# A change to a kernel

A Trainium2 kernel in raw Bass. Each change is traced through the code before it is run; then its result is given, and at the end why.

## The inputs

From the reference program:

~~~python
D_MODEL = 1024
BATCH = 1
SEQ = 1024
DEPTH = 1
DEC_BATCH = 1
DEC_SEQ = 64
PAST_LEN = 512
CHUNK = 64
D_MIX = D_MODEL
D_SSM = D_MIX // 2
D_CONV = D_MIX - D_SSM
SSM_GROUP = 16
N_SSM_GROUPS = D_SSM // SSM_GROUP
SSM_STATE = 64
CONV_WIDTH = 3
CONV_HEADS = 8
D_PROJ = D_SSM + 3 * D_CONV
N_EXPERTS = 64
TOP_K = 6
N_EXPERT_GROUPS = 8
TOPK_GROUPS = 4
D_EXPERT = 256
D_SHARED = D_EXPERT
ROUTED_SCALE = 2.5
MOE_BLOCK = 128
DEEPNORM_ALPHA = (2.0 * DEPTH) ** 0.25
DEEPNORM_BETA = (8.0 * DEPTH) ** -0.25
LN_EPS = 1e-5
RMS_EPS = 1e-6
kernel_name = 'hybrid_s5_shortconv_moe_stream'
~~~

The reference program's inputs, by name, type and shape:

~~~text
x_prompt: float32 [1, 1024, 1024]
x_sample: float32 [1, 64, 1024]
state_ssm_re: float32 [1, 1, 32, 64]
state_ssm_im: float32 [1, 1, 32, 64]
cache_conv: float32 [1, 1, 2, 512]
ln_in_g: float32 [1024]
ln_in_b: float32 [1024]
w_in: float32 [1, 1024, 2048]
lam_re: float32 [1, 32, 64]
lam_im: float32 [1, 32, 64]
log_dt: float32 [1, 32]
ssm_b_re: float32 [1, 32, 64, 16]
ssm_b_im: float32 [1, 32, 64, 16]
ssm_c_re: float32 [1, 32, 16, 64]
ssm_c_im: float32 [1, 32, 16, 64]
ssm_d: float32 [1, 512]
w_glu: float32 [1, 512, 512]
b_glu: float32 [1, 512]
conv_w: float32 [1, 3, 512]
beta_ssm: float32 [1, 512]
beta_conv: float32 [1, 512]
w_out: float32 [1, 1024, 1024]
ln1_g: float32 [1, 1024]
ln1_b: float32 [1, 1024]
w_router: float32 [1, 1024, 64]
router_bias: float32 [1, 64]
w_gate: float32 [1, 64, 1024, 256]
w_up: float32 [1, 64, 1024, 256]
w_down: float32 [1, 64, 256, 1024]
ws_gate: float32 [1, 1024, 256]
ws_up: float32 [1, 1024, 256]
ws_down: float32 [1, 256, 1024]
ln2_g: float32 [1, 1024]
ln2_b: float32 [1, 1024]
~~~

## The kernel

This version passes the check below. Parts that the changes do not touch are left out, as marked.

~~~python
from contextlib import ExitStack
import numpy as np
import concourse.bass as bass
from concourse import mybir
ALU = mybir.AluOpType
ACT = mybir.ActivationFunctionType
F32 = mybir.dt.float32
F32R = mybir.dt.float32r
I32 = mybir.dt.int32
BF16 = mybir.dt.bfloat16
P = 128
D = 1024
# ... lines 13 to 16 left out
N_TILES = (N_TOK + P - 1) // P
LAST_ROWS = N_TOK - (N_TILES - 1) * P
ROWS = N_TILES * P
D_HALF = 512
KH = D_HALF // P
GROUPS = 32
GC = 16
STATE = 64
GT = P // GC
T = 8
NK = N_TOK // T
NKP = N_PROMPT // T
# ... lines 29 to 32 left out
D_EXP = 256
ROUTED_SCALE = 2.5
SLOT_SETS = N_TILES + 1
CW = 384
# ... lines 37 to 50 left out
    def link(ins, sem=own):
        count[sem] = count.get(sem, 0) + 1
        ins.then_inc(sem, 1)
        eng.wait_ge(sem, count[sem])
# ... lines 55 to 59 left out
class Pools:
# ... lines 61 to 63 left out
    def sb(self, name, shape, dt=F32):
        return self.ctx.enter_context(self.nc.sbuf_tensor(f"{self.stage}_{name}", shape, dt))
    def ps(self, name, shape, dt=F32):
        return self.ctx.enter_context(self.nc.psum_tensor(f"{self.stage}_{name}", shape, dt))
    def sem(self, name):
        self.sems.append(self.nc.alloc_semaphore(f"{self.stage}_{name}"))
        return self.sems[-1]
    def clear(self):
        if self.sems:
            self.nc.clear_and_free_semaphores(self.sems)
            self.nc.all_engine_barrier()
def trunk_stage(nc, io, keep, co):
    with ExitStack() as ctx:
        m = Pools(nc, ctx, "trunk")
        x = m.sb("x", [P, N_TILES, D])
# ... lines 79 to 86 stand in the diff
        rows = m.sb("rows", [GROUPS, 5, P])
        ldt = m.sb("ldt", [GROUPS, 1])
        crow = m.sb("crow", [P, KH, P])
        crow_sw = m.sb("crow_sw", [P, KH, P])
        par = m.sb("par", [P, 5, GROUPS])
        t = m.sb("t", [P, 12, GROUPS])
        ang = m.sb("ang", [P, 2, GROUPS])
# ... lines 94 to 106 stand in the diff
        s_dt, s_arg, s_mag, s_ang, s_sin, s_bsw = (m.sem(n) for n in ("dt", "arg", "mag", "ang", "sin", "bsw"))
        s_v, s_g = m.sem("v"), m.sem("g")
        block = ctx.enter_context(nc.Block())
        def dup(dst, src, order):
            return [(dst[:, 64 * h:64 * h + 64], src[w]) for h, w in enumerate(order)]
        @block.sync
        def _(sp):
            h0 = (io.state_ssm_re[0, 0], io.state_ssm_im[0, 0])
            lr = (io.lam_re[0],) * 2
            li = (io.lam_im[0],) * 2
            for k, (src, order) in enumerate((
                    (lr, (0, 1)), (li, (0, 1)), (h0, (0, 1)), (h0, (1, 0)))):
                slot = (0, 1, 3, 4)[k]
                for dst, s in dup(rows[:, slot, :], src, order):
                    sp.dma_start(dst, s).then_inc(s_par, 16)
            with nc.allow_non_contiguous_dma(reason="a column of step sizes"):
                sp.dma_start(ldt[:, :], io.log_dt.rearrange("a g -> g a")).then_inc(s_par, 16)
            for i in range(N_TILES - 1):
                sp.dma_start(x[:, i, :], io.x_prompt[0, i * P:(i + 1) * P, :]).then_inc(s_x[i], 16)
            sp.dma_start(x[0:LAST_ROWS, N_TILES - 1, :], io.x_sample[0]).then_inc(s_x[N_TILES - 1], 16)
# ... lines 127 to 132 left out
        def _(act):
            act.dma_start(bs[0:64, :, :], io.ssm_b_re[0].rearrange("g p c -> p g c")).then_inc(s_b, 16)
            act.dma_start(bs[64:128, :, :], io.ssm_b_im[0].rearrange("g p c -> p g c")).then_inc(s_b, 16)
            act.dma_start(lng[:, :], io.ln_in_g.partition_broadcast(P)).then_inc(s_ln, 16)
            act.dma_start(lnb[:, :], io.ln_in_b.partition_broadcast(P)).then_inc(s_ln, 16)
# ... lines 138 to 140 left out
            act.dma_start(crow[:, :, 64:128], c_im).then_inc(s_c, 16)
            act.dma_start(crow_sw[:, :, 0:64], c_im).then_inc(s_c, 16)
            act.dma_start(crow_sw[:, :, 64:128], c_re).then_inc(s_c, 16)
            act.wait_ge(s_parc, 1)
            act.activation(t[:, 0, :], par[:, 2, :], ACT.Exp).then_inc(s_dt, 1)
            act.wait_ge(s_arg, 1)
# ... lines 147 to 160 stand in the diff
                act.mul(scaled[:, i % 2, :], x[:, i, :], ALPHA).then_inc(s_scaled, 1)
                for half in range(2):
                    n = 2 * i + half
                    act.wait_ge(s_tr, n + 1)
# ... lines 165 to 170 stand in the diff
            link(pool.memset(x[64:128, N_TILES - 1, :], 0.0))
            link(pool.memset(ones_sq[:, :], 1.0))
            link(pool.affine_select(out=keep.ident[:, :], in_=ones_sq[:, :], compare_op=ALU.is_equal, fill=0.0,
                                    base=0, pattern=[[-1, P]], channel_multiplier=1))
            link(pool.memset(eps[:, :], LN_EPS))
            link(pool.memset(co.sign[64:128, :], -1.0))
            pool.memset(co.sign[0:64, :], 1.0).then_inc(s_const, 1)
            pool.wait_ge(s_const, 1)
            for i in range(N_TILES):
                pool.wait_ge(s_gain, i + 1)
                if i == 0:
                    pool.wait_ge(s_ln, 32)
                pool.tensor_tensor(x[:, i, :], x[:, i, :], lnb[:, :], ALU.add).then_inc(s_h, 1)
        @block.tensor
        def _(pe):
            pe.wait_ge(s_const, 1)
            pe.wait_ge(s_rows, 1)
            for k in range(5):
                tr = pe.transpose(pso[:, 0, k * GROUPS:(k + 1) * GROUPS], rows[:, k, :],
                                  keep.ident[0:GROUPS, 0:GROUPS])
            tr.then_inc(s_part, 1)
            pe.wait_ge(s_c, 64)
            for v, src in enumerate((crow, crow_sw)):
                if v:
                    pe.wait_ge(s_crd, 1)
                for k in range(KH):
                    tr = pe.transpose(pso[:, 1, k * P:(k + 1) * P], src[:, k, :], keep.ident[:, :])
                tr.then_inc(s_part, 1)
            for i in range(N_TILES):
                pe.wait_ge(s_h, i + 1)
                for half in range(2):
                    n = 2 * i + half
                    if n >= 4:
                        pe.wait_ge(s_ev, n - 3)
                    for k in range(4):
                        c = (4 * half + k) * P
                        tr = pe.transpose(pst[:, n % 4, k, :], x[:, i, c:c + P], keep.ident[:, :])
                    tr.then_inc(s_tr, 1)
        @block.vector
        def _(v):
            link = chain(v, s_v)
            tt, ts, stt = v.tensor_tensor, v.tensor_scalar, v.scalar_tensor_tensor
            def cmul(outr, outi, ar, ai, br, bi, tmp):
                tt(tmp[0], ar, br, ALU.mult)
                tt(tmp[1], ai, bi, ALU.mult)
                tt(tmp[2], ar, bi, ALU.mult)
                link(tt(tmp[3], ai, br, ALU.mult))
                tt(outr, tmp[0], tmp[1], ALU.subtract)
                link(tt(outi, tmp[2], tmp[3], ALU.add))
            v.wait_ge(s_par, 16 * 9)
            link(v.tensor_copy(rows[:, 2, :], ldt[:, 0:1].to_broadcast([GROUPS, P])))
            v.sem_inc(s_rows, 1)
            v.wait_ge(s_part, 1)
            v.tensor_copy(par[:, :, :], pso[:, 0, 0:5 * GROUPS].rearrange("p (a g) -> p a g", a=5)).then_inc(s_parc, 1)
            v.wait_ge(s_parc, 1)
# ... lines 226 to 230 left out
            for k in range(2):
                n = t[:, 6 + k, :]
                link(ts(n, th, float(1 / (2 * np.pi)), 0.25 * k, ALU.mult, ALU.add))
                link(ts(n, n, ROUND, None, ALU.add))
                link(ts(n, n, ROUND, None, ALU.subtract))
                link(stt(out=ang[:, k, :], in0=n, scalar=-TWO_PI_HI, in1=th, op0=ALU.mult, op1=ALU.add))
                link(stt(out=ang[:, k, :], in0=n, scalar=-TWO_PI_MID, in1=ang[:, k, :], op0=ALU.mult, op1=ALU.add))
                link(stt(out=ang[:, k, :], in0=n, scalar=-TWO_PI_LO, in1=ang[:, k, :], op0=ALU.mult, op1=ALU.add))
                if k:
                    link(ts(ang[:, k, :], ang[:, k, :], float(np.pi / 2), None, ALU.add))
                link(ts(ang[:, k, :], ang[:, k, :], PI_BELOW, -PI_BELOW, ALU.min, ALU.max))
# ... lines 242 to 244 left out
            sin, cos, mag = t[:, 4, :], t[:, 5, :], t[:, 2, :]
            tmp = [t[:, k, :] for k in (8, 9, 10, 11)]
            def unit(c, s):
                tt(tmp[0], c, c, ALU.mult)
                link(tt(tmp[1], s, s, ALU.mult))
                link(tt(tmp[2], tmp[0], tmp[1], ALU.add))
# ... lines 251 to 267 stand in the diff
            link(tt(tmp[1], li, li, ALU.mult))
# ... lines 269 to 274 stand in the diff
            link(tt(tmp[3], ar1, li, ALU.mult))
            tt(tmp[0], tmp[0], tmp[1], ALU.add)
            link(tt(tmp[2], tmp[3], tmp[2], ALU.subtract))
# ... lines 278 to 289 stand in the diff
            qrb, nqb = bc(qr, 2, GC), bc(nqi, 2, GC)
# ... lines 291 to 338 stand in the diff
        RING = 3
        hT = keep.hT
        gT, ycT = keep.gT[:, :, 0:N_TOK], keep.ycT[:, :, 0:N_TOK]
        win = m.sb("win", [P, RING, KD, P])
        v_sb = m.sb("v", [P, N_TOK])
# ... lines 344 to 356 left out
        dd = m.sb("dd", [GC, GROUPS, GC])
        t1, t2 = m.sb("t1", [P, GT * (T + 1) * GC]), m.sb("t2", [P, GT * (T + 1) * GC])
        cos, sin, dec = (m.sb(n, [P, GT, NK]) for n in ("cos", "sin", "dec"))
        q1, q2 = m.sb("q1", [P, GT * NKP // 2]), m.sb("q2", [P, GT * NKP // 2])
# ... lines 361 to 363 left out
        fin = m.sb("fin", [P, 2, 2, GROUPS])
        swap = m.sb("swap", [P, P])
        fo = m.sb("fo", [GROUPS, 2, P])
        proj = m.ps("proj", [P, 3, 512])
        sb = m.ps("ssm", [P, 4, 512])
        misc = m.ps("misc", [P, 512])
        s_w = [m.sem(f"w{i}") for i in range(RING)]
        s_small, s_const = m.sem("small"), m.sem("const")
# ... lines 372 to 455 left out
        def _(act):
            n = 0
            for kind, c in order:
                if kind in ("u", "v", "gb"):
                    for (lo, ln) in TOK_CHUNKS:
                        i = first[(kind, c)] + TOK_CHUNKS.index((lo, ln))
                        act.wait_ge(s_proj, i + 1)
                        src = proj[:, i % 3, 0:ln]
                        if kind == "u":
                            dst = gT[:, c, :].rearrange("p (s k) -> p k s", s=T)[:, lo // T:(lo + ln) // T, :]
                            src = src.rearrange("p (k s) -> p k s", s=T)
                        elif kind == "v":
                            dst = v_sb[:, lo:lo + ln]
                            if c and lo == 0:
                                act.wait_ge(s_cv, c)
                        else:
                            dst = gb[:, lo:lo + ln]
                            if c and lo == 0:
                                act.wait_ge(s_conv, c)
                        act.activation(dst, src, ACT.Copy).then_inc(s_pact, 1)
                if kind == "S":
                    if c:
                        act.wait_ge(s_bu, 3 * c)
                    for h in range(2):
                        act.wait_ge(s_bpt, 2 * c + h + 1)
                        src = sb[:, h, :].rearrange("p (g q) -> p g q", g=4)
                        act.activation(bt[:, 4 * h:4 * h + 4, :], src, ACT.Copy).then_inc(s_bt, 1)
                        act.activation(btsw[:, 4 * h:4 * h + 4, 0:64], src[:, :, 64:128], ACT.Copy).then_inc(s_bt, 1)
                        act.activation(btsw[:, 4 * h:4 * h + 4, 64:128], src[:, :, 0:64], ACT.Copy).then_inc(s_bt, 1)
                if kind == "Y":
                    if c:
                        act.wait_ge(s_yout, 16 * T * c)
                    for j, (g0, gn) in enumerate(TRIPLES):
                        act.wait_ge(s_y, 3 * c + j + 1)
                        act.activation(y[:, g0:g0 + gn, :], sb[:, j, 0:gn * NK].rearrange("p (g k) -> p g k", g=gn),
                                       ACT.Copy).then_inc(s_yev, 1)
# ... lines 492 to 497 stand in the diff
            link(pool.memset(hs[:, :, 0:1], 0.0))
            link(pool.memset(hs[:, :, NKP:NKP + 1], 0.0))
            link(pool.memset(swap[:, :], 0.0))
            link(pool.affine_select(out=swap[:, :], in_=swap[:, :], compare_op=ALU.not_equal, fill=-1.0,
                                    base=-64, pattern=[[-1, P]], channel_multiplier=1))
# ... lines 503 to 505 left out
            pool.tensor_tensor(dd[:, :, :], dd[:, :, :], bc(keep.ident[0:GC, 0:GC], 1, GROUPS),
                               ALU.mult).then_inc(s_const, 1)
            pool.wait_ge(s_const, 1)
            for c in range(KH):
# ... lines 510 to 512 left out
                link(pool.memset(cos[:, :, 0:1], 1.0))
                link(pool.memset(sin[:, :, 0:1], 0.0))
                for lvl in range(7):
                    n = 1 << lvl
                    er, ei = bc(co.er[:, gs, lvl], 2, n), bc(co.eis[:, gs, lvl], 2, n)
                    a, b = (t[:, 0:GT * n].rearrange("p (g k) -> p g k", g=GT) for t in (q1, q2))
                    link(pool.tensor_tensor(a, cos[:, :, 0:n], er, ALU.mult))
                    link(pool.tensor_tensor(b, sin[:, :, 0:n], ei, ALU.mult))
                    link(pool.tensor_tensor(cos[:, :, n:2 * n], a, b, ALU.subtract))
                    link(pool.tensor_tensor(a, sin[:, :, 0:n], er, ALU.mult))
                    link(pool.tensor_tensor(b, cos[:, :, 0:n], ei, ALU.mult))
                    link(pool.tensor_tensor(sin[:, :, n:2 * n], a, b, ALU.add))
                link(pool.tensor_copy(cos[:, :, NKP:NK], cos[:, :, 0:NK - NKP]))
                link(pool.tensor_copy(sin[:, :, NKP:NK], sin[:, :, 0:NK - NKP]))
                link(pool.tensor_copy(dec[:, :, :], bc(co.decay[:, gs], 2, NK)))
# ... lines 528 to 530 left out
            with nc.allow_non_contiguous_dma(reason="a few columns"):
                for c in range(KH):
                    pool.wait_ge(s_cv, c + 1)
                    for dst, col in ((io.out_conv_p, N_PROMPT), (io.out_conv_s, N_TOK + 2)):
# ... lines 535 to 538 left out
        def _(pe):
            pn = 0
            for kind, c in order:
# ... lines 542 to 552 left out
                if kind == "S":
# ... lines 554 to 556 left out
                    for h in range(2):
                        for q in range(4):
                            tr = pe.transpose(sb[:, h, q * P:(q + 1) * P], bp[:, 4 * h + q, :], keep.ident[:, :])
                        tr.then_inc(s_bpt, 1)
# ... lines 561 to 597 left out
        def _(v):
            link = chain(v, s_v)
            tt, ts, stt = v.tensor_tensor, v.tensor_scalar, v.scalar_tensor_tensor
            v.wait_ge(s_small, 16 * 6)
            def coefficients(c):
# ... lines 603 to 624 left out
                v.wait_ge(s_const, 1)
# ... lines 626 to 633 left out
            def scan(c):
# ... lines 635 to 651 left out
                if c == 0:
                    v.wait_ge(s_const, 1)
# ... lines 654 to 677 left out
            def conv(c):
                v.wait_ge(s_const, 1)
# ... lines 680 to 697 left out
            v.tensor_copy(fo[:, :, :].rearrange("p a b -> p (a b)"), misc[0:GROUPS, 0:2 * P]).then_inc(s_finc, 2)
# ... lines 699 to 706 left out
        w.eps = m.sb("eps", [P, 2])
# ... lines 708 to 710 left out
def gate_stage(nc, io, keep, w):
    with ExitStack() as ctx:
# ... lines 713 to 719 left out
        sq = m.sb("sq", [P, 2, CW])
# ... lines 721 to 728 left out
        s_const, s_g, s_v = m.sem("const"), m.sem("gch"), m.sem("vch")
        s_gelu, s_glu, s_sig, s_mix, s_sq, s_added = (m.sem(n) for n in ("gelu", "glu", "sig", "mix", "sq", "added"))
# ... lines 731 to 736 left out
        PIECES = [("out", k) for k in range(KD)] + [("rt", 0)] + [("in", k) for k in range(KD // 2)] + [("dn", 0), ("dn", 1)]
# ... lines 738 to 753 left out
        def _(sp):
# ... lines 755 to 760 left out
            for j, (kind, k) in enumerate(PIECES):
# ... lines 762 to 767 left out
                if kind == "in":
                    for half, src in enumerate((io.ws_gate, io.ws_up)):
                        src = src[0].rearrange("(k p) n -> p k n", p=P)[:, 2 * k:2 * k + 2, :]
                        sp.dma_start(at[:, :, D_EXP * half:D_EXP * (half + 1)], src).then_inc(s_raw[j % 3], 16)
# ... lines 772 to 776 left out
        def _(act):
            act.wait_ge(s_const, 1)
# ... lines 779 to 783 left out
            def square(n):
# ... lines 785 to 789 left out
                dst = ssq[:, 0, lo:lo + ln] if mo == 0 else sq[:, n % 2, 0:ln]
                act.activation(dst, gT[:, mo, lo:lo + ln], ACT.Square).then_inc(s_sq, 1)
            def high(j):
                at, hi, _ = place(j)
                act.wait_ge(s_raw[j % 3], 16 * loads(j))
                scale = beta[:, j:j + 1] if PIECES[j][0] == "out" else 1.0
                act.activation(hi, at, ACT.Copy, scale=scale).then_inc(s_high, 1)
            for n, (ch, mo) in enumerate(glu):
# ... lines 798 to 801 left out
                act.activation(sig[:, n % 2, 0:ln], pl[:, n % 4, 0:ln], ACT.Sigmoid,
                               bias=bglu[:, mo:mo + 1]).then_inc(s_sig, 1)
# ... lines 804 to 809 left out
            act.activation(w.rr[:, :, :].rearrange("p a b -> p (a b)"), pm[:, 0:2 * N_TILES], ACT.Sqrt,
                           bias=w.eps[:, 0:1], scale=1.0 / D_HALF).then_inc(s_rt, 1)
        @block.gpsimd
        def _(pool):
# ... lines 814 to 819 left out
            pool.memset(w.eps[:, 1:2], LN_EPS).then_inc(s_const, 1)
# ... lines 821 to 828 left out
            for j in range(KD, len(PIECES)):
                at, hi, lo = place(j)
                pool.wait_ge(s_high, j + 1)
                pool.tensor_tensor(lo, at, hi.bitcast(F32), ALU.subtract).then_inc(s_low_pool, 1)
# ... lines 833 to 859 left out
        def _(v):
            link = chain(v, s_v)
            tt, stt = v.tensor_tensor, v.scalar_tensor_tensor
            v.wait_ge(s_const, 1)
            v.wait_ge(s_gelu, KH)
            def add_square(n):
# ... lines 866 to 868 left out
                if mo:
                    if n >= 2:
                        v.wait_ge(s_added, added(n - 1))
                    tt(ssq[:, 0, lo:lo + ln], ssq[:, 0, lo:lo + ln], sq[:, n % 2, 0:ln], ALU.add).then_inc(s_added, 1)
            def low(j):
                at, hi, lo = place(j)
                v.wait_ge(s_high, j + 1)
                stt(out=lo, in0=at, scalar=beta[:, j:j + 1], in1=hi.bitcast(F32), op0=ALU.mult,
                    op1=ALU.subtract).then_inc(s_low_dve, 1)
# ... lines 878 to 889 left out
def project_stage(nc, io, keep, w):
    with ExitStack() as ctx:
        m = Pools(nc, ctx, "proj")
        gT, ycT = keep.gT, keep.ycT
        lng, lnb = m.sb("lng", [P, D]), m.sb("lnb", [P, D])
# ... lines 895 to 898 left out
        stats = m.sb("stats", [P, 2, 6])
        mv = m.sb("mv", [P, 2])
        rs = m.sb("rs", [P, 2])
        sg = m.sb("sg", [P, D_EXP])
# ... lines 903 to 908 left out
        s_ln, s_v = m.sem("ln"), m.sem("vch")
        s_res, s_tok, s_acc = m.sem("res"), [m.sem(f"tok{k}") for k in range(3)], [
            m.sem(f"acc{k}") for k in range(3)]
        s_inh, s_inl, s_po, s_z, s_zd, s_std, s_rstd, s_nm, s_gain, s_x = (
            m.sem(n) for n in ("inh", "inl", "po", "z", "zd", "std", "rstd", "nm", "gain", "x"))
        s_tr, s_xh, s_xl, s_rl, s_lg, s_pg, s_silu, s_hid, s_ht, s_hh, s_hl, s_pd, s_ao = (
            m.sem(n) for n in ("tr", "xh", "xl", "rl", "lg", "pg", "silu", "hid", "ht", "hh", "hl", "pd", "ao"))
# ... lines 916 to 918 left out
        def _(sp):
            sp.dma_start(res[:, :], io.resid[0:P, :]).then_inc(s_res, 16)
            sp.dma_start(lng[:, :], io.ln1_g[0].partition_broadcast(P)).then_inc(s_ln, 16)
            sp.dma_start(lnb[:, :], io.ln1_b[0].partition_broadcast(P)).then_inc(s_ln, 16)
# ... lines 923 to 926 left out
        def _(act):
# ... lines 928 to 946 left out
            def normalise(i):
                act.wait_ge(s_zd, i + 1)
                act.activation(rs[:, 0:1], mv[:, 1:2], ACT.Sqrt, bias=w.eps[:, 1:2]).then_inc(s_std, 1)
                act.wait_ge(s_rstd, i + 1)
                act.activation(x[:, i % 3, :], x[:, i % 3, :], ACT.Identity, bias=rs[:, 1:2],
                               scale=rs[:, 0:1]).then_inc(s_nm, 1)
            def silu(i):
# ... lines 954 to 958 left out
                act.activation(sg[:, :], pg[:, 0:D_EXP], ACT.Silu).then_inc(s_silu, 1)
# ... lines 960 to 972 left out
        def _(pool):
            pool.wait_ge(s_ln, 32)
            for i in steps:
                if i < N_TILES:
                    pool.wait_ge(s_gain, i + 1)
                    pool.tensor_tensor(x[:, i % 3, :], x[:, i % 3, :], lnb[:, :], ALU.add).then_inc(s_x, 1)
                    pool.wait_ge(s_x, i + 1)
# ... lines 980 to 988 left out
        def _(pe):
# ... lines 990 to 1006 left out
            def turn_hid(i):
# ... lines 1008 to 1010 left out
                for k in range(2):
                    tr = pe.transpose(pm[:, 128 + k * P:128 + (k + 1) * P], hid[:, k * P:(k + 1) * P], keep.ident[:, :])
                tr.then_inc(s_ht, 1)
            def turn_x(i):
                pe.wait_ge(s_x, i + 1)
                for h in range(2):
                    if i >= 2:
                        pe.wait_ge(s_ao, 2 * (i - 2) + h + 1)
                    for k in range(4):
                        tr = pe.transpose(pt[:, h, k * P:(k + 1) * P], x[:, i % 3, (4 * h + k) * P:(4 * h + k + 1) * P],
                                          keep.ident[:, :])
                    tr.then_inc(s_tr, 1)
# ... lines 1023 to 1052 left out
        def _(v):
            link = chain(v, s_v)
            tt, stt = v.tensor_tensor, v.scalar_tensor_tensor
            def in_low(i):
                for part, src in enumerate((gT, ycT)):
                    ks = slice(KH * part, KH * (part + 1))
                    v.wait_ge(s_inh, 2 * i + part + 1)
# ... lines 1060 to 1075 left out
            def norm(i):
                link(v.bn_aggr(mv[:, :], stats[:, :, :]), s_zd)
                v.wait_ge(s_std, i + 1)
# ... lines 1079 to 1082 left out
                if i == 0:
                    v.wait_ge(s_ln, 32)
                tt(x[:, i % 3, :], x[:, i % 3, :], lng[:, :], ALU.mult).then_inc(s_gain, 1)
            def hid_low(i):
                v.wait_ge(s_hh, i + 1)
                tt(hid_l[:, :, :], pm[:, 128:384].rearrange("p (k t) -> p k t", k=2), hid_h[:, :, :].bitcast(F32),
                   ALU.subtract).then_inc(s_hl, 1)
# ... lines 1090 to 1124 left out
def routing_stage(nc, io, keep, rt):
    with ExitStack() as ctx:
        m = Pools(nc, ctx, "route")
        NT, NE, NG = N_TILES, N_EXP, N_EGRP
        bias = m.sb("bias", [P, NE])
# ... lines 1130 to 1160 left out
        ps = m.ps("ps", [P, 4, 512])
        pt = m.ps("pt", [P, 512])
        s_bias, s_const, s_g, s_v = m.sem("bias"), m.sem("const"), m.sem("gch"), m.sem("vch")
# ... lines 1164 to 1167 left out
        def _(sp):
            sp.dma_start(bias[:, :], io.router_bias[0].partition_broadcast(P)).then_inc(s_bias, 16)
# ... lines 1170 to 1173 left out
        def _(pool):
# ... lines 1175 to 1194 left out
            pool.memset(rt.tab[:, :, :], 0).then_inc(s_const, 1)
        @block.tensor
        def _(pe):
# ... lines 1198 to 1206 left out
            pe.transpose(pt[0:1, P:2 * P], jo[:, 0:1], keep.ident[:, :]).then_inc(s_t, 1)
        @block.vector
        def _(v):
            link = chain(v, s_v)
            tt, ts, stt = v.tensor_tensor, v.tensor_scalar, v.scalar_tensor_tensor
            v.wait_ge(s_bias, 16)
            v.wait_ge(s_sig, 1)
            v.wait_ge(s_const, 1)
# ... lines 1215 to 1254 left out
            src = wt
            for k in range(3):
                link(v.tensor_copy(rt.parts[:, :, :, k], src[:, :, :]))
                if k < 2:
                    link(tt(rest[:, :, :], src[:, :, :], rt.parts[:, :, :, k], ALU.subtract))
                    src = rest
# ... lines 1261 to 1303 left out
def expert_stage(nc, io, keep, rt):
    with ExitStack() as ctx:
# ... lines 1306 to 1312 left out
        tmp = m.sb("tmp", [P, 2])
# ... lines 1314 to 1317 left out
        sg = m.sb("sg", [P, 2, D_EXP])
# ... lines 1319 to 1326 left out
        up_done, down_done, x_turned, info_done, hid_turned = (m.sem(n) for n in ("gu", "dn", "tr", "im", "ht"))
# ... lines 1328 to 1359 left out
        def _(sp):
            def gate_up(e, par, until):
# ... lines 1362 to 1364 left out
                for half, src, sem in ((0, w_g, gate_in), (1, w_u, up_in)):
                    wait(sp, sem, e * 16)
                    sp.sem_inc(sp_go, 1)
                    src = src[e:e + 1] if isinstance(e, int) else src[bass.ds(e, 1)]
                    sp.dma_start(raw_up[:, par, :, D_EXP * half:D_EXP * (half + 1)],
                                 src.rearrange("a p k n -> (a p) k n")).then_inc(sem, 16)
            def down(e, par, until):
# ... lines 1372 to 1376 left out
                src = w_d[e:e + 1] if isinstance(e, int) else w_d[bass.ds(e, 1)]
                sp.dma_start(raw_dn[:, par, :, :], src.rearrange("a p k n -> (a p) k n")).then_inc(down_in, 16)
# ... lines 1379 to 1387 left out
        def _(act):
# ... lines 1389 to 1407 left out
            def silu(n, par):
                wait(act, up_done, n + 1)
                wait(act, hid_done, n - 1)
                act.activation(sg[:, par, :], p_gu[:, par, 0:D_EXP], ACT.Silu).then_inc(silu_done, 1)
# ... lines 1412 to 1441 left out
        def _(pool):
# ... lines 1443 to 1459 left out
            def up_low(n, par):
# ... lines 1461 to 1463 left out
                pool.tensor_tensor(up_l[:, par, DVE_K:, :],
                                   raw_up[:, bass.ds(slot, 1), DVE_K:, :].rearrange("p a k n -> p (a k) n"),
                                   up_h[:, par, DVE_K:, :].bitcast(F32), ALU.subtract).then_inc(up_l_pool, 1)
            def down_low(n, par):
# ... lines 1468 to 1470 left out
                pool.tensor_tensor(dn_l[:, par, 1, :],
                                   raw_dn[:, bass.ds(slot, 1), 1, :].rearrange("p a n -> p (a n)"),
                                   dn_h[:, par, 1, :].bitcast(F32), ALU.subtract).then_inc(dn_l_pool, 1)
# ... lines 1474 to 1493 left out
        def _(pe):
# ... lines 1495 to 1518 left out
            def turn_x(n, par):
                wait(pe, gathered[par], dma_count(n, par))
                wait(pe, xl_done, n)
                for k in range(KD):
                    tr = pe.transpose(p_tr[:, k // 4, (k % 4) * P:(k % 4 + 1) * P], xg[:, par, k * P:(k + 1) * P],
                                      keep.ident[:, :])
                tr.then_inc(x_turned, 1)
# ... lines 1526 to 1532 left out
            def turn_hid(n, par):
                wait(pe, hid_done, n + 1)
                wait(pe, hidl_done, n)
                for k in range(2):
                    tr = pe.transpose(p_ht[:, k * P:(k + 1) * P], hid[:, par, k * P:(k + 1) * P], keep.ident[:, :])
                tr.then_inc(hid_turned, 1)
# ... lines 1539 to 1553 left out
        def _(v):
            tt, ts, stt = v.tensor_tensor, v.tensor_scalar, v.scalar_tensor_tensor
# ... lines 1556 to 1564 left out
                def link(ins):
                    count[0] += 1
                    ins.then_inc(s_v, 1)
                    v.wait_ge(s_v, n * LINKS + count[0])
# ... lines 1569 to 1589 left out
            def up_low(n, par):
                slot = entry(v, 2, n, 1)
                wait(v, up_h_done, n * 2 + 1)
                tt(up_l[:, par, 0:DVE_K, :], raw_up[:, bass.ds(slot, 1), 0:DVE_K, :].rearrange("p a k n -> p (a k) n"),
                   up_h[:, par, 0:DVE_K, :].bitcast(F32), ALU.subtract).then_inc(up_l_dve, 1)
            def down_low(n, par):
                slot = entry(v, 2, n, 1)
                wait(v, dn_h_done, n * 2 + 1)
                tt(dn_l[:, par, 0, :], raw_dn[:, bass.ds(slot, 1), 0, :].rearrange("p a n -> p (a n)"),
                   dn_h[:, par, 0, :].bitcast(F32), ALU.subtract).then_inc(dn_l_dve, 1)
# ... lines 1600 to 1610 left out
            def hid_low(n, par):
                wait(v, hidh_done, n + 1)
                tt(hid_l[:, par, :, :], p_ht[:, 0:2 * P].rearrange("p (k t) -> p k t", k=2),
                   hid_h[:, par, :, :].bitcast(F32), ALU.subtract).then_inc(hidl_done, 1)
# ... lines 1615 to 1636 left out
def final_stage(nc, io, keep):
    with ExitStack() as ctx:
        m = Pools(nc, ctx, "final")
        x = m.sb("x", [P, N_TILES, D])
        lng, lnb = m.sb("lng", [P, D]), m.sb("lnb", [P, D])
        stats = m.sb("stats", [P, N_TILES, 2, 6])
        mv = m.sb("mv", [P, N_TILES, 2])
        rs = m.sb("rs", [P, N_TILES, 2])
        eps = m.sb("eps", [P, 1])
        s_x = [m.sem(f"x{i}") for i in range(N_TILES)]
        s_ln, s_eps, s_stat, s_std, s_rs, s_nm, s_gain, s_y, s_out, s_v = (
            m.sem(n) for n in ("ln", "eps", "stat", "std", "rs", "nm", "gain", "y", "out", "vch"))
        block = ctx.enter_context(nc.Block())
        @block.sync
        def _(sp):
            for i in range(N_TILES):
                sp.dma_start(x[:, i, :], io.acc[i * P:(i + 1) * P, :]).then_inc(s_x[i], 16)
# ... lines 1654 to 1661 left out
        def _(pool):
            pool.memset(eps[:, :], LN_EPS).then_inc(s_eps, 1)
            pool.wait_ge(s_ln, 32)
            for i in range(N_TILES):
                pool.wait_ge(s_gain, i + 1)
                pool.tensor_tensor(x[:, i, :], x[:, i, :], lnb[:, :], ALU.add).then_inc(s_y, 1)
        @block.scalar
        def _(act):
            act.dma_start(lng[:, :], io.ln2_g[0].partition_broadcast(P)).then_inc(s_ln, 16)
            act.dma_start(lnb[:, :], io.ln2_b[0].partition_broadcast(P)).then_inc(s_ln, 16)
            act.wait_ge(s_eps, 1)
            for i in range(N_TILES):
                act.wait_ge(s_stat, i + 1)
                act.activation(rs[:, i, 0:1], mv[:, i, 1:2], ACT.Sqrt, bias=eps[:, 0:1]).then_inc(s_std, 1)
                act.wait_ge(s_rs, i + 1)
                act.activation(x[:, i, :], x[:, i, :], ACT.Identity, bias=rs[:, i, 1:2],
                               scale=rs[:, i, 0:1]).then_inc(s_nm, 1)
        @block.vector
        def _(v):
            link = chain(v, s_v)
            def scale(i):
                v.wait_ge(s_std, i + 1)
                link(v.reciprocal(rs[:, i, 0:1], rs[:, i, 0:1]))
                v.scalar_tensor_tensor(out=rs[:, i, 1:2], in0=mv[:, i, 0:1], scalar=-1.0, in1=rs[:, i, 0:1],
                                       op0=ALU.mult, op1=ALU.mult).then_inc(s_rs, 1)
            def gain(i):
                v.wait_ge(s_nm, i + 1)
                if i == 0:
                    v.wait_ge(s_ln, 32)
                v.tensor_tensor(x[:, i, :], x[:, i, :], lng[:, :], ALU.mult).then_inc(s_gain, 1)
            for i in range(N_TILES):
                v.wait_ge(s_x[i], 16)
                v.bn_stats(stats[:, i, 0, :], x[:, i, 0:512])
                link(v.bn_stats(stats[:, i, 1, :], x[:, i, 512:]))
                v.bn_aggr(mv[:, i, :], stats[:, i, :, :]).then_inc(s_stat, 1)
# ... lines 1697 to 1700 left out
def build(nc, args):
# ... lines 1702 to 1723 left out
    with ExitStack() as ctx:
        m = Pools(nc, ctx, "keep")
        keep = Names()
        keep.ident = m.sb("ident", [P, P])
        keep.scores = m.sb("scores", [P, N_TILES, N_EXP])
        with ExitStack() as half:
# ... lines 1730 to 1732 left out
            with ExitStack() as first:
# ... lines 1734 to 1736 left out
                co.sign = f.sb("sign", [P, 1])
                co.pr = f.sb("pr", [P, GROUPS, T + 1])
                co.pi = f.sb("pi", [P, GROUPS, T + 1])
                co.prs = f.sb("prs", [P, GROUPS, T + 1])
                co.npi = f.sb("npi", [P, GROUPS, T + 1])
                co.nsi = f.sb("nsi", [P, GROUPS, T + 1])
                co.bb = f.sb("bb", [P, GROUPS, GC])
                co.bbsw = f.sb("bbsw", [P, GROUPS, GC])
                co.cs = f.sb("cs", [P, KH * P])
                co.csw = f.sb("csw", [P, KH * P])
                co.h0 = f.sb("h0", [P, GROUPS])
# ... lines 1748 to 1753 stand in the diff
            output_stage(nc, io, keep)
        with ExitStack() as moe:
            r = Pools(nc, moe, "rt")
            rt = Names()
            rt.slot = r.sb("slot", [P, P * SLOT_SETS])
            rt.dummy = r.sb("dummy", [P, 1])
# ... lines 1760 to 1791 left out
~~~

## The check

Each version is built for the chip and then run in the instruction-level simulator with its race detector on. The run must end, and the outputs must be finite and agree with the reference within bounds. A version can fail by a data race, a semaphore race, a deadlock, NaN or inf, wrong values, a read of memory that it has not written, or a refusal by the build. The simulator fills memory that was never written with NaN and refuses most reads of bytes that still belong to an earlier tile. The race detector takes semaphore waits and drains, with what follows from them, as order. Queue order serves between TensorE's matmuls and transposes, except in the row-tile case below; on another engine it does not order a compute instruction's write after an earlier compute instruction's read, whatever the distance. It also counts as data races, when nothing orders them, two engines on one PSUM bank and 32-partition quadrant, reads included; two matmuls from different row tiles of one tiling mode into one bank and quadrant; and two Pool instructions in which different Q7 cores both read or both write the same 16 partitions, the cores being counted from each operand's start partition. A wait on an engine's compute instruction covers its earlier compute instructions. Most reads of SBUF or PSUM bytes last written under another tensor's name are refused, padding included.

## Change 1, to the kernel above

~~~diff
--- before.py
+++ after.py
@@ -79,8 +79,7 @@
         lng, lnb = m.sb("lng", [P, D]), m.sb("lnb", [P, D])
         stats = m.sb("stats", [P, N_TILES, 2, 6])
         mv = m.sb("mv", [P, N_TILES, 2])
-        rstd = m.sb("rstd", [P, N_TILES])
-        nmr = m.sb("nmr", [P, N_TILES])
+        rs = m.sb("rs", [P, N_TILES, 2])
         scaled = m.sb("scaled", [P, 2, D])
         eps = m.sb("eps", [P, 1])
         ones_sq = m.sb("ones_sq", [P, P])
@@ -94,13 +93,12 @@
         tb = m.sb("tb", [P, 2, GROUPS, GC])
         bs = m.sb("bs", [P, GROUPS, GC])
         bsw = m.sb("bsw", [P, GROUPS, GC])
-        sq = m.sb("sq", [P, 3, GROUPS])
         pst = m.ps("pst", [P, 4, 4, P])
         pso = m.ps("pso", [P, 2, 512])
         s_x = [m.sem(f"x{i}") for i in range(N_TILES)]
         s_ln, s_par, s_b, s_c = m.sem("ln"), m.sem("par"), m.sem("b"), m.sem("c")
         s_const, s_pool = m.sem("const"), m.sem("pool")
-        s_stat, s_std, s_rstd = m.sem("stat"), m.sem("std"), m.sem("rstd")
+        s_stat, s_std, s_rs = m.sem("stat"), m.sem("std"), m.sem("rs")
         s_norm, s_gain, s_h, s_tr, s_ev = m.sem("norm"), m.sem("gain"), m.sem("h"), m.sem("tr"), m.sem("ev")
         s_scaled, s_hp = m.sem("scaled"), [m.sem("hp0"), m.sem("hp1")]
         s_rows, s_part, s_parc, s_crd = m.sem("rows"), m.sem("part"), m.sem("parc"), m.sem("crd")
@@ -147,14 +145,8 @@
             act.activation(t[:, 2, :], t[:, 1, :], ACT.Exp).then_inc(s_mag, 1)
             act.wait_ge(s_ang, 1)
             act.activation(t[:, 4:6, :], ang[:, :, :], ACT.Sin).then_inc(s_sin, 1)
-            act.wait_ge(s_stat, 1)
             act.wait_ge(s_const, 1)
-            act.activation(rstd[:, :], mv[:, :, 1], ACT.Sqrt, bias=eps[:, 0:1]).then_inc(s_std, 1)
-            act.wait_ge(s_rstd, 1)
-            for i in range(N_TILES):
-                act.activation(x[:, i, :], x[:, i, :], ACT.Identity, bias=nmr[:, i:i + 1],
-                               scale=rstd[:, i:i + 1]).then_inc(s_norm, 1)
-            for i in range(N_TILES):
+            def turned(i):
                 act.wait_ge(s_h, i + 1)
                 if i >= 2:
                     act.wait_ge(s_hp[i % 2], 16 * (i // 2))
@@ -165,6 +157,16 @@
                     w = P if i < N_TILES - 1 else LAST_ROWS
                     act.activation(keep.hT[:, 4 * half:4 * half + 4, i * P:i * P + w],
                                    pst[:, n % 4, :, 0:w], ACT.Copy).then_inc(s_ev, 1)
+            for i in range(N_TILES):
+                act.wait_ge(s_stat, i + 1)
+                act.activation(rs[:, i, 0:1], mv[:, i, 1:2], ACT.Sqrt, bias=eps[:, 0:1]).then_inc(s_std, 1)
+                act.wait_ge(s_rs, i + 1)
+                act.activation(x[:, i, :], x[:, i, :], ACT.Identity, bias=rs[:, i, 1:2],
+                               scale=rs[:, i, 0:1]).then_inc(s_norm, 1)
+                if i >= 4:
+                    turned(i - 4)
+            for i in range(N_TILES - 4, N_TILES):
+                turned(i)
         @block.gpsimd
         def _(pool):
             link = chain(pool, s_pool)
@@ -251,17 +253,45 @@
                 link(ts(tmp[2], tmp[2], -0.5, 1.5, ALU.mult, ALU.add))
                 tt(c, c, tmp[2], ALU.mult)
                 link(tt(s, s, tmp[2], ALU.mult))
+            def stats_of(i):
+                v.wait_ge(s_x[i], 16)
+                v.bn_stats(stats[:, i, 0, :], x[:, i, 0:512])
+                link(v.bn_stats(stats[:, i, 1, :], x[:, i, 512:]))
+                v.bn_aggr(mv[:, i, :], stats[:, i, :, :]).then_inc(s_stat, 1)
+            def scale_of(i):
+                v.wait_ge(s_std, i + 1)
+                link(v.reciprocal(rs[:, i, 0:1], rs[:, i, 0:1]))
+                stt(out=rs[:, i, 1:2], in0=mv[:, i, 0:1], scalar=-1.0, in1=rs[:, i, 0:1], op0=ALU.mult,
+                    op1=ALU.mult).then_inc(s_rs, 1)
+            def gain_of(i):
+                v.wait_ge(s_ln, 32)
+                v.wait_ge(s_norm, i + 1)
+                tt(x[:, i, :], x[:, i, :], lng[:, :], ALU.mult).then_inc(s_gain, 1)
+            def layer_norm(step):
+                if step < N_TILES:
+                    stats_of(step)
+                if 1 <= step <= N_TILES:
+                    scale_of(step - 1)
+                if step >= 2:
+                    gain_of(step - 2)
+            v.wait_ge(s_const, 1)
+            stats_of(0)
             unit(cos, sin)
+            layer_norm(1)
             pr, pi = co.pr, co.pi
             v.memset(pr[:, :, 0], 1.0)
             v.memset(pi[:, :, 0], 0.0)
             tt(pr[:, :, 1], mag, cos, ALU.mult)
             link(tt(pi[:, :, 1], mag, sin, ALU.mult))
             cmul(pr[:, :, 2], pi[:, :, 2], pr[:, :, 1], pi[:, :, 1], pr[:, :, 1], pi[:, :, 1], tmp)
+            layer_norm(2)
             for lo in (1, 2):
                 cmul(pr[:, :, 2 + lo], pi[:, :, 2 + lo], pr[:, :, lo], pi[:, :, lo], pr[:, :, 2], pi[:, :, 2], tmp)
+            layer_norm(3)
             for lo in (1, 2, 3, 4):
                 cmul(pr[:, :, 4 + lo], pi[:, :, 4 + lo], pr[:, :, lo], pi[:, :, lo], pr[:, :, 4], pi[:, :, 4], tmp)
+                if lo % 2:
+                    layer_norm(4 + lo // 2)
             den, ar1 = t[:, 6, :], t[:, 7, :]
             ai = pi[:, :, 1]
             tt(tmp[0], lr, lr, ALU.mult)
@@ -269,6 +299,7 @@
             link(tt(den, tmp[0], tmp[1], ALU.add))
             v.reciprocal(den, den)
             link(ts(ar1, pr[:, :, 1], -1.0, None, ALU.add))
+            layer_norm(6)
             tt(tmp[0], ar1, lr, ALU.mult)
             tt(tmp[1], ai, li, ALU.mult)
             tt(tmp[2], ai, lr, ALU.mult)
@@ -278,12 +309,13 @@
             qr, nqi = t[:, 0, :], t[:, 1, :]
             tt(qr, tmp[0], den, ALU.mult)
             link(tt(nqi, tmp[2], den, ALU.mult))
-            v.wait_ge(s_const, 1)
+            layer_norm(7)
             sg = co.sign[:, 0:1]
             link(ts(nqi, nqi, sg, None, ALU.mult))
             tt(co.nsi[:, :, :], pi[:, :, :], sg.unsqueeze(2).to_broadcast([P, GROUPS, 9]), ALU.mult)
             tt(co.prs[:, :, :], pr[:, :, :], sg.unsqueeze(2).to_broadcast([P, GROUPS, 9]), ALU.mult)
             link(ts(co.npi[:, :, :], pi[:, :, :], -1.0, None, ALU.mult))
+            layer_norm(8)
             v.wait_ge(s_b, 32)
             v.tensor_copy(bsw[0:64, :, :], bs[64:128, :, :])
             link(v.tensor_copy(bsw[64:128, :, :], bs[0:64, :, :]))
@@ -291,48 +323,21 @@
             tt(tb[:, 0], bs[:, :, :], qrb, ALU.mult)
             link(tt(tb[:, 1], bsw[:, :, :], nqb, ALU.mult))
             link(tt(co.bb[:, :, :], tb[:, 0], tb[:, 1], ALU.add))
+            layer_norm(9)
             tt(tb[:, 0], bsw[:, :, :], qrb, ALU.mult)
             link(tt(tb[:, 1], bs[:, :, :], nqb, ALU.mult))
             link(tt(co.bbsw[:, :, :], tb[:, 0], tb[:, 1], ALU.subtract))
+            layer_norm(10)
             tt(tmp[0], h0, pr[:, :, 8], ALU.mult)
             link(tt(tmp[1], h0sw, co.nsi[:, :, 8], ALU.mult))
             v.tensor_copy(co.h0[:, :], h0)
             link(tt(co.ah0[:, :], tmp[0], tmp[1], ALU.subtract))
-            er, ei, mg = sq[:, 0, :], sq[:, 1, :], sq[:, 2, :]
-            v.tensor_copy(er, cos)
-            v.tensor_copy(mg, mag)
-            link(v.tensor_copy(ei, sin))
-            for k in range(3):
-                tt(mg, mg, mg, ALU.mult)
-                cmul(er, ei, er, ei, er, ei, tmp)
-                unit(er, ei)
-            v.tensor_copy(co.decay[:, :], mg)
-            for lvl in range(7):
-                v.tensor_copy(co.er[:, :, lvl], er)
-                link(ts(co.eis[:, :, lvl], ei, sg, None, ALU.mult))
-                if lvl < 6:
-                    cmul(er, ei, er, ei, er, ei, tmp)
-                    unit(er, ei)
+            v.tensor_copy(co.turn[:, 0, :], cos)
+            v.tensor_copy(co.turn[:, 1, :], sin)
+            v.tensor_copy(co.turn[:, 2, :], mag)
             for k, dst in enumerate((co.cs, co.csw)):
                 v.wait_ge(s_part, 2 + k)
                 v.tensor_copy(dst[:, :], pso[:, 1, :]).then_inc(s_crd, 1)
-            v.wait_ge(s_const, 1)
-            for i in range(N_TILES):
-                v.wait_ge(s_x[i], 16)
-                for h in range(2):
-                    st = v.bn_stats(stats[:, i, h, :], x[:, i, h * 512:(h + 1) * 512])
-            link(st)
-            for i in range(N_TILES):
-                ag = v.bn_aggr(mv[:, i, :], stats[:, i, :, :])
-            ag.then_inc(s_stat, 1)
-            v.wait_ge(s_std, 1)
-            link(v.reciprocal(rstd[:, :], rstd[:, :]))
-            stt(out=nmr[:, :], in0=mv[:, :, 0], scalar=-1.0, in1=rstd[:, :], op0=ALU.mult,
-                op1=ALU.mult).then_inc(s_rstd, 1)
-            v.wait_ge(s_ln, 32)
-            for i in range(N_TILES):
-                v.wait_ge(s_norm, i + 1)
-                tt(x[:, i, :], x[:, i, :], lng[:, :], ALU.mult).then_inc(s_gain, 1)
 def mixing_stage(nc, io, keep, co):
     with ExitStack() as ctx:
         m = Pools(nc, ctx, "mix")
@@ -492,6 +497,33 @@
         @block.gpsimd
         def _(pool):
             link = chain(pool, s_g)
+            def product(outr, outi, ar, ai, br, bi, t):
+                link(pool.tensor_tensor(t[0], ar, br, ALU.mult))
+                link(pool.tensor_tensor(t[1], ai, bi, ALU.mult))
+                link(pool.tensor_tensor(t[2], ar, bi, ALU.mult))
+                link(pool.tensor_tensor(t[3], ai, br, ALU.mult))
+                link(pool.tensor_tensor(outr, t[0], t[1], ALU.subtract))
+                link(pool.tensor_tensor(outi, t[2], t[3], ALU.add))
+            def unit(c, s, t):
+                link(pool.tensor_tensor(t[0], c, c, ALU.mult))
+                link(pool.tensor_tensor(t[1], s, s, ALU.mult))
+                link(pool.tensor_tensor(t[2], t[0], t[1], ALU.add))
+                link(pool.tensor_scalar(t[2], t[2], -0.5, 1.5, ALU.mult, ALU.add))
+                link(pool.tensor_tensor(c, c, t[2], ALU.mult))
+                link(pool.tensor_tensor(s, s, t[2], ALU.mult))
+            cr, ci, mg = (co.turn[:, k, :] for k in range(3))
+            tmp = [q1[:, k * GROUPS:(k + 1) * GROUPS] for k in range(4)]
+            for k in range(3):
+                link(pool.tensor_tensor(mg, mg, mg, ALU.mult))
+                product(cr, ci, cr, ci, cr, ci, tmp)
+                unit(cr, ci, tmp)
+            link(pool.tensor_copy(co.decay[:, :], mg))
+            for lvl in range(7):
+                link(pool.tensor_copy(co.er[:, :, lvl], cr))
+                link(pool.tensor_scalar(co.eis[:, :, lvl], ci, co.sign[:, 0:1], None, ALU.mult))
+                if lvl < 6:
+                    product(cr, ci, cr, ci, cr, ci, tmp)
+                    unit(cr, ci, tmp)
             link(pool.memset(kf[:, :, :, :], 0.0))
             link(pool.memset(cv[:, 0:2], 0.0))
             link(pool.memset(hc[:, :, 0:1], 0.0))
@@ -1748,6 +1780,7 @@
                 co.ah0 = f.sb("ah0", [P, GROUPS])
                 co.er = f.sb("er", [P, GROUPS, 7])
                 co.eis = f.sb("eis", [P, GROUPS, 7])
+                co.turn = f.sb("turn", [P, 3, GROUPS])
                 co.decay = f.sb("decay", [P, GROUPS])
                 trunk_stage(nc, io, keep, co)
                 mixing_stage(nc, io, keep, co)
~~~

### Trace

1. Hunks in order.
 - Trunk buffers: `rstd` and `nmr` become `rs` [P, 9, 2]; `sq` goes; semaphore `s_rstd` becomes `s_rs`.
 - Scalar queue: the one-shot Sqrt and the two tile loops become one loop that does Sqrt, Identity and, from i = 4, `turned(i - 4)`. The last four `turned` calls follow it.
 - Vector queue: `stats_of`, `scale_of`, `gain_of` and `layer_norm(step)` are interleaved with the coefficient arithmetic. The rotation powers move out, `co.turn` receives cos, sin and mag, and the old layer-norm block at the end goes.
 - Mixing stage, gpsimd: `product` and `unit` build `co.decay`, `co.er` and `co.eis` from `co.turn`, with scratch in `q1`.
 - `build`: `co.turn` [P, 3, 32] is added.

2. Sizes. N_TOK is 1024 + 64 = 1088, so N_TILES = 9 and LAST_ROWS = 64. `rs` takes 9·2·4 = 72 bytes, equal to the 36 + 36 removed. `sq` gave up 384 bytes and `co.turn` takes 384. Scratch `tmp` uses 4·32 = 128 columns of `q1`, which has 8·128/2 = 512. Space does not decide anything.

3. Does every tile get every layer-norm step? The calls are `stats_of(0)`, then `layer_norm` with 1, 2, 3, then 4 (lo = 1) and 5 (lo = 3), then 6, 7, 8, 9, 10. Stats run for 0 to 8, scale for 0 to 8 (steps 1 to 9), and gain for 0 to 8 (steps 2 to 10). The counts of `s_stat`, `s_rs` and `s_gain` each reach 9, so no trip is missing.

4. Are the statistics ordered? `stats_of` waits `s_x[i]`, links the second `bn_stats`, and a wait on it covers the first; then `bn_aggr` increments `s_stat`. Scalar waits `s_stat` i + 1, writes `rs[:, i, 0:1]` and increments `s_std`. Vector waits that, links the reciprocal, and writes `rs[:, i, 1:2]` with `s_rs`. Scalar waits `s_rs` before Identity. Each value has a wait between writer and reader. The padded half of tile 8 is zeroed on gpsimd ahead of `s_const`, and `v.wait_ge(s_const, 1)` now stands before `stats_of(0)`. Gpsimd reaches that increment without waiting on Vector, so that move is safe.

5. Now the wait cycle question: can `turned(i - 4)`, inside the Scalar loop, be served at that time? In trip 4 Scalar does Sqrt and Identity for tile 4, then `turned(0)`. That waits `act.wait_ge(s_h, i + 1)`, i.e. 1. Gain of tile 0 is done in `layer_norm(2)`, and gpsimd adds the bias after `s_gain` 1, so `s_h` reaches 1. Next, `act.wait_ge(s_tr, n + 1)` with n = 0 needs `s_tr` 1 from the tensor queue.

6. What does the tensor queue do before tile 0? It waits `s_const` and `s_rows`, does five transposes (`s_part` 1), waits `s_c` 64, transposes `crow` (`s_part` 2), and for v = 1 meets `pe.wait_ge(s_crd, 1)`. Only after that come the `crow_sw` transposes and then `for i in range(N_TILES)`, whose transposes increment `s_tr`. So `s_tr` 1 requires `s_crd` 1.

7. Who increments `s_crd`? The printed place is on Vector: `v.tensor_copy(dst[:, :], pso[:, 1, :]).then_inc(s_crd, 1)`, in the loop over `(co.cs, co.csw)`. In the new order that loop stands after `layer_norm(10)` and after the three copies into `co.turn`. Could an omitted line increment it? Vector's omitted ranges 226 to 230 and 242 to 244 sit in the setup of the coefficients; the printed loop copies both banks' contents and accounts for both counts, so nothing printed suggests another source.

8. Can Vector get there? Step by step against Scalar:
 - `layer_norm(1)`: stats 1, scale 0 waits `s_std` 1; Scalar trip 0 gives it.
 - `layer_norm(2)` to `layer_norm(5)`: scale 1 to 4 wait `s_std` 2 to 5, given by Scalar trips 1 to 4. Trips 0 to 3 contain no `turned`, and in trip 4 the Sqrt precedes `turned(0)`. Gains 0 to 3 wait `s_norm` 1 to 4, also given.
 - `layer_norm(6)`: stats 6 run, then `scale_of(5)` waits `v.wait_ge(s_std, 6)`. That Sqrt is the first activation of Scalar trip 5, which follows `turned(0)` of trip 4.

9. The cycle is closed. Vector, in `layer_norm(6)`, waits `s_std` 6. Scalar, in `turned(0)`, waits `s_tr` 1. The tensor queue waits `s_crd` 1. Vector's increment of `s_crd` lies behind `layer_norm(6)` in its own stream. Every queue runs its waits in program order, and none of the three can go on. Gpsimd has finished tiles 0 to 3 and waits `s_gain` 5, so it frees nobody. In the old text the `s_crd` copies stood before the statistics, so the tensor queue was through its `crow_sw` part before any tile was waited for.

10. Does timing offer an escape? `s_std` holds 5 at most until `turned(0)` ends, and the four-tile lead is fixed by `if i >= 4`. The DMA waits `s_hp` apply only from tile 2. The cycle holds on every schedule.

11. Does a race come first? Vector's new ops in the coefficient code touch only `x`, `stats`, `mv` and `rs`, which that code does not use. A gain writes x[:, i] after `s_norm`, which itself follows the statistics read through `s_stat`. PSUM use is unchanged up to the stall: bank 0 of `pso` is copied by Vector after `s_part` 1, and the `crow` transposes go to the other bank of [P, 2, 512], 2 KiB each. No earlier failure shows.

12. The rest, briefly. In the mixing stage each gpsimd op is linked, as the Trainium skill's GPSIMD page warns consecutive Pool instructions need when another core's partitions are read; the operands are SBUF fp32. `co.turn` is written in trunk before it is read under the same name. These places look sound but are not reached.

13. Weighing: the sole fault found is the wait cycle Vector, Scalar, tensor, Vector in the trunk stage, independent of timing. The forecast is that the run stops in the trunk stage with Vector waiting for `s_std` 6.

Verdict before the run: it deadlocks (chance of passing: 3 in 100).

### Result

The version deadlocked.

~~~text
DeadlockException: Deadlock detected!
simulate(): machine quiescent with 56 timeline(s) still parked — deadlock:
  core 0 I-130: parked on SemWait { wait: SyncWait { sync_type: semaphore, id: 121, ant_name: Some("trunk_tr"), wait_mode: sem_ge_imm, wait_value: Some(1), wait_reg: None }, receive_overhead_ns: 8 }
  core 0 I-228: parked on SemWait { wait: SyncWait { sync_type: semaphore, id: 119, ant_name: Some("trunk_gain"), wait_mode: sem_ge_imm, wait_value: Some(5), wait_reg: None }, receive_overhead_ns: 35 }
[cut]
~~~

## Trying a fix

Step 9 of the trace found this cycle. `trunk_tr` with value 1 is Scalar's wait in `turned(0)`; `trunk_gain` with value 5 is gpsimd's wait for tile 4. The repair must issue both `s_crd` copies before `layer_norm(6)`; the `co.turn` copies move along, so that later links cover them.

~~~diff
--- before.py
+++ after.py
@@ -293,4 +293,10 @@
                 if lo % 2:
                     layer_norm(4 + lo // 2)
+            v.tensor_copy(co.turn[:, 0, :], cos)
+            v.tensor_copy(co.turn[:, 1, :], sin)
+            v.tensor_copy(co.turn[:, 2, :], mag)
+            for k, dst in enumerate((co.cs, co.csw)):
+                v.wait_ge(s_part, 2 + k)
+                v.tensor_copy(dst[:, :], pso[:, 1, :]).then_inc(s_crd, 1)
             den, ar1 = t[:, 6, :], t[:, 7, :]
             ai = pi[:, :, 1]
@@ -333,10 +339,4 @@
             v.tensor_copy(co.h0[:, :], h0)
             link(tt(co.ah0[:, :], tmp[0], tmp[1], ALU.subtract))
-            v.tensor_copy(co.turn[:, 0, :], cos)
-            v.tensor_copy(co.turn[:, 1, :], sin)
-            v.tensor_copy(co.turn[:, 2, :], mag)
-            for k, dst in enumerate((co.cs, co.csw)):
-                v.wait_ge(s_part, 2 + k)
-                v.tensor_copy(dst[:, :], pso[:, 1, :]).then_inc(s_crd, 1)
 def mixing_stage(nc, io, keep, co):
     with ExitStack() as ctx:
~~~

Vector reaches the copies after `layer_norm(5)`, which needs only `s_std` 5. The tensor queue then gets `s_crd` 1, finishes `crow_sw` and serves tile 0, so `turned(0)` ends and `s_std` 6 follows. Counts and space are unchanged, and cos, sin and mag are final by then. The remaining risk is the gpsimd rotation code in the mixing stage, which the failing run never reached, and its left-out readers; it looks sound. Chance of passing: 84 in 100.

The patched version passed the check.

The run confirms that issuing the copies before `layer_norm(6)` opens the cycle and bears out the mixing code; no chip run was made. It cures the fault and keeps the interleaving, but Vector now waits `s_part` 2 and 3 ahead of later steps.

"must issue both": the tensor queue needs the first increment; the second copy could stay late. Nor is moving a copy the only repair: calling every `turned` after Scalar's norm loop would open the cycle as well (not run). "needs only `s_std` 5": `layer_norm(5)` also waits `s_x[5]`, `s_ln` 32 and `s_norm` 4.

## Why change 1 failed

The deciding rule comes from the code: each queue runs its waits in program order, and waits that form a loop across queues never end. The Trainium skill's page on debugging hangs names unsatisfiable semaphore waits as a cause of a hang, so a chip would hang too (not run). Before the change, Vector's release of the shared `pso` bank depended on no tile's layer norm.

The trace in hindsight. The forecast was right. Step 9 decided it, with steps 5 to 8 supplying the edges.

Two false wordings, neither on the cycle. Step 7: "the printed loop copies both banks' contents"; both copies read the one bank `pso[:, 1, :]`, which is why `s_crd` existed. Step 11: "touch only `x`, `stats`, `mv` and `rs`"; `gain_of` also reads `lng`.

Step 7 rested partly on left-out Vector lines for the absence of another `s_crd` increment; the deadlock, and the pass once the printed copies moved earlier, bear its reading out. Step 12's mixing-stage code was not reached in the failing run; the patched version leaves it unchanged and passes.

To carry over. When work is interleaved into a queue that other engines feed, follow each wait moved earlier back through the other queues to the increment it needs, including bank-reuse handshakes whose release stayed at the end of a stream.
